# A change to a kernel

A Trainium2 kernel in Tile. Each change is traced through the code before it is run; then its result is given, and at the end why.

## The inputs

From the reference program:

~~~python
D_MODEL = 2048
BATCH = 1
SEQ = 256
DEPTH = 2
HEAD_DIM = 128
N_HEADS = D_MODEL // HEAD_DIM
BRANCH_WIDTH = N_HEADS * HEAD_DIM
DSWA_PATTERNS = ((128, 1), (512, 4), (2048, 16))
N_GROUPS = 3
DSWA_QBLOCK = 128
MOBA_BLOCK = 256
MOBA_TOPK = 3
MOBA_QCHUNK = 16
N_MIXERS = 2
N_A = (DEPTH + 1) // 2
N_B = DEPTH // 2
A_IN_WIDTH = (3 * N_GROUPS + 1) * BRANCH_WIDTH
B_IN_WIDTH = 4 * BRANCH_WIDTH
EPS = 1e-6
NEG = -1e30
kernel_name = "hybrid_dilated_moba_adaln_trunk"
_drawn_inputs = setup_inputs
def setup_inputs(seed: int = 0) -> dict:
    key = jax.random.key(seed)
    ks = jax.random.split(key, 10)
    f32 = jnp.float32
    x = jax.random.normal(ks[0], (BATCH, SEQ, D_MODEL), f32)
    c = jax.random.normal(ks[1], (BATCH, D_MODEL), f32)
    norm_w = 1.0 + 0.02 * jax.random.normal(ks[2], (DEPTH, D_MODEL), f32)
    mod_w = jax.random.normal(ks[3], (DEPTH, D_MODEL, 3 * D_MODEL), f32) * (0.5 * D_MODEL ** -0.5)
    mod_b = 0.02 * jax.random.normal(ks[4], (DEPTH, 3 * D_MODEL), f32)
    a_w_in = jax.random.normal(ks[5], (N_A, D_MODEL, A_IN_WIDTH), f32) * D_MODEL ** -0.5
    a_w_out = jax.random.normal(ks[6], (N_A, BRANCH_WIDTH, D_MODEL), f32) * BRANCH_WIDTH ** -0.5
    b_w_in = jax.random.normal(ks[7], (N_B, D_MODEL, B_IN_WIDTH), f32) * D_MODEL ** -0.5
    b_w_out = jax.random.normal(ks[8], (N_B, BRANCH_WIDTH, D_MODEL), f32) * BRANCH_WIDTH ** -0.5
    final_norm_w = 1.0 + 0.02 * jax.random.normal(ks[9], (D_MODEL,), f32)
    return {"x": x, "c": c, "norm_w": norm_w, "mod_w": mod_w, "mod_b": mod_b,
            "a_w_in": a_w_in, "a_w_out": a_w_out, "b_w_in": b_w_in, "b_w_out": b_w_out,
            "final_norm_w": final_norm_w}
def setup_inputs(seed=0):
    import zlib
    import numpy as np
    out = dict(_drawn_inputs(seed))
    spreads = {}
    factors = {'norm_w': 8.0, 'mod_b': 4.903, 'final_norm_w': 2.791}
    for name, (base, spread) in spreads.items():
        noise = np.random.default_rng([zlib.crc32(name.encode()), seed]).standard_normal(out[name].shape)
        drawn = base * np.exp(spread * noise) if base else spread * noise
        out[name] = __import__('jax').numpy.asarray(drawn.astype(out[name].dtype))
    for name, factor in factors.items():
        out[name] = (out[name] * factor).astype(out[name].dtype)
    return out
~~~

## The kernel

This version passes the check below.

~~~python
import math
from contextlib import ExitStack
import numpy as np
import concourse.bass as bass
import concourse.tile as tile
from concourse import mybir
from concourse.masks import make_identity
from concourse._compat import with_exitstack
F32 = mybir.dt.float32
F32R = mybir.dt.float32r
AF = mybir.ActivationFunctionType
ALU = mybir.AluOpType
AX = mybir.AxisListType
P = 128
S = 256
D = 2048
KC = D // P
H = 16
DH = 128
EPS = 1e-6
SCALE = DH ** -0.5
GC = 512
NB = 4
SLOPES = [2.0 ** (-8.0 * (i + 1) / H) for i in range(H)]
MASKED = -1.0e33
def distance_masks():
    m = np.arange(P)
    def block(tq, tk, rule):
        d = (2 * m[:, None] + tq) - (2 * m[None, :] + tk)
        return np.where(rule(d), -d.astype(np.float32), np.float32(MASKED)).astype(np.float32)
    near = lambda d: (d >= 0) & (d <= 128)
    every = lambda n: (lambda d: (d >= 0) & (d % n == 0))
    causal = lambda d: d >= 0
    cols = [block(0, 0, near), block(0, 1, near), block(0, 0, every(4)), block(0, 0, every(16)),
            block(1, 0, near), block(1, 1, near)]
    cols += [block(tq, tk, causal) for tq in range(2) for tk in range(2)]
    return np.ascontiguousarray(np.concatenate(cols, axis=1))
@with_exitstack
def trunk_kernel(ctx: ExitStack, tc: tile.TileContext, x, c, norm_w, mod_w, mod_b, a_w_in, a_w_out,
                 b_w_in, b_w_out, final_norm_w, dmask, out):
    nc = tc.nc
    pool = lambda name, bufs, **k: ctx.enter_context(tc.tile_pool(name=name, bufs=bufs, **k))
    const = pool("const", 1)
    hpool = pool("hpool", 1)
    ypool = pool("ypool", 1)
    rawp = pool("rawp", 5)
    wp = pool("wp", NB)
    tp = pool("tp", 3)
    ptp = pool("ptp", 2)
    tmpp = pool("tmpp", 1)
    maccp = pool("maccp", 2)
    small = pool("small", 4)
    actp = pool("actp", 1)
    PS = bass.MemoryType.PSUM
    ps_acc = pool("ps_acc", 2, space=PS)
    ps_s = pool("ps_s", 1, space=PS)
    ps_t = pool("ps_t", 1, space=PS)
    ps_o = pool("ps_o", 1, space=PS)
    ps_y = pool("ps_y", 1, space=PS)
    ctx.enter_context(tc.manual_schedule())
    x_v = x[0].rearrange("(m a) d -> m a d", a=2)
    out_v = out[0].rearrange("(m a) d -> m a d", a=2)
    xnT = [ypool.tile([P, 8, S], F32, name=f"xnT{i}", tag=f"y{i}") for i in range(2)]
    xin = [ypool.tile([P, D], F32, name=f"xin{i}", tag=f"y{2 + i}") for i in range(2)]
    rows = tp.tile([P, 512], F32, name="t")
    rows_c, rows_n, rows_b, cs = rows[:KC, 0:P], rows[:2 * KC, P:2 * P], rows[:96, 2 * P:3 * P], rows[:KC, 3 * P:]
    nc.scalar.dma_start(rows_c, c.rearrange("o (k p) -> (o k) p", p=P))
    nc.scalar.dma_start(rows_n, norm_w.rearrange("l (k p) -> (l k) p", p=P))
    nc.scalar.dma_start(rows_b, mod_b.rearrange("l (k p) -> (l k) p", p=P))
    gate = const.tile([P, D], F32, name="gate")
    dm = const.tile([P, 10 * P], F32, name="dm")
    ident = const.tile([P, P], F32, name="ident")
    make_identity(nc, ident)
    ones = const.tile([P, P], F32, name="ones")
    nc.gpsimd.memset(ones, 1.0)
    nhalf = const.tile([P, 2], F32, name="nhalf")
    nc.gpsimd.memset(nhalf, -0.5)
    ccT = const.tile([P, KC], F32, name="ccT")
    nwT = const.tile([P, 2 * KC], F32, name="nwT")
    mbT = const.tile([P, 96], F32, name="mbT")
    abB = const.tile([P, 2 * KC], F32, name="abB")
    ssp = const.tile([P, 8], F32, name="ssp")
    nc.scalar.activation(cs, rows_c, AF.Silu)
    pst = ps_t.tile([P, 512], F32, name="pst", tag="t")
    nc.tensor.transpose(pst[:, 0:KC], cs, ident[:KC, :KC])
    nc.vector.tensor_copy(ccT, pst[:, 0:KC])
    psn = ps_y.tile([P, 512], F32, name="py", tag="yt")
    nc.tensor.transpose(psn[:, 16:48], rows_n, ident[:32, :32])
    nc.tensor.transpose(psn[:, 48:144], rows_b, ident[:96, :96])
    nc.vector.tensor_copy(nwT, psn[:, 16:48])
    nc.vector.tensor_copy(mbT, psn[:, 48:144])
    for l in range(2):
        m1 = mbT[:, 48 * l + 16:48 * l + 32]
        nc.vector.tensor_scalar(m1, m1, 1.0, None, op0=ALU.add)
    slots = {}
    def slot(i, name, dtype=F32):
        if i < 12:
            return actp.tile([P, 1024], dtype, name=name, tag=f"a{i}")
        y = 2 + (i - 12) // 2
        if i % 2 == 0:
            slots[y] = ypool.tile([P, 2048], F32, name=f"ext{y}", tag=f"y{y}")
        return slots[y][:, (i % 2) * 1024:(i % 2 + 1) * 1024]
    def mac(acc, raw, kc, first):
        if first:
            nc.vector.tensor_scalar(acc, raw, ccT[:, kc:kc + 1], None, op0=ALU.mult)
        else:
            nc.vector.scalar_tensor_tensor(acc, raw, ccT[:, kc:kc + 1], acc, op0=ALU.mult, op1=ALU.add)
    STRIPS = [1, 2, 2, 2, 1]
    strip_acc = {}
    start_ps = ps_t.tile([P, 512], F32, name="pst", tag="t")
    start_acc = maccp.tile([P, 1024], F32, name="macc", tag="macc")
    def start_unit(u):
        part, i = 1 - u // 4, u % 4
        raw = rawp.tile([P, 4, 256], F32, name="raw", tag="raw")
        src = mod_w[0, i * 512:(i + 1) * 512, part * D:part * D + 256]
        nc.sync.dma_start(raw, src.rearrange("(c p) n -> p c n", p=P))
        for k in range(4):
            kc = 4 * i + k
            if u < 4 or u > 5:
                mac(start_acc[:, part * 256:(part + 1) * 256], raw[:, k], kc, (u, k) in ((0, 0), (6, 0)))
                continue
            for b in range(2):
                nc.tensor.matmul(start_ps[:, b:b + 1], raw[:, k, b * P:(b + 1) * P], ccT[:, kc:kc + 1],
                                 start=u == 4 and k == 0 and b == 0, stop=False, skip_group_check=True)
    def start_sums():
        for n in (2, 3, 0, 1):
            nc.tensor.matmul(start_ps[:, n:n + 1], start_acc[:, n * P:(n + 1) * P], ones[:, 0:1], start=False,
                             stop=True, skip_group_check=True)
        return start_ps
    def strip_unit(s, u):
        w = 256 * STRIPS[s]
        n = 1024 // w
        part, i = divmod(u, KC // n)
        if u == 0:
            strip_acc[s] = maccp.tile([P, 1024], F32, name="macc", tag="macc")
        raw = rawp.tile([P, n, w], F32, name="raw", tag="raw")
        n0 = part * D + sum(STRIPS[:s]) * 256
        nc.sync.dma_start(raw, mod_w[0, i * n * P:(i + 1) * n * P, n0:n0 + w].rearrange("(c p) n -> p c n", p=P))
        for k in range(n):
            mac(strip_acc[s][:, part * w:(part + 1) * w], raw[:, k], i * n + k, i == 0 and k == 0)
    piece_acc = {}
    def piece_unit(layer, part, half, kc):
        key = (layer, part, half)
        if kc == 0:
            piece_acc[key] = maccp.tile([P, 1024], F32, name="macc", tag="macc")
        raw = rawp.tile([P, 1024], F32, name="raw", tag="raw")
        n0 = part * D + half * 1024
        nc.sync.dma_start(raw, mod_w[layer, kc * P:(kc + 1) * P, n0:n0 + 1024])
        mac(piece_acc[key], raw, kc, kc == 0)
    def column_sums(acc, n):
        pc = ps_t.tile([P, 512], F32, name="pst", tag="t")
        for b in range(n):
            nc.tensor.matmul(pc[:, b:b + 1], acc[:, b * P:(b + 1) * P], ones[:, 0:1], start=True, stop=True)
        return pc
    def gate_end(layer, half, n):
        pg = ps_t.tile([P, 512], F32, name="pst", tag="t")
        nc.tensor.matmul(pg, ones, piece_acc[layer, 2, half][:, n * 512:(n + 1) * 512], start=True, stop=True)
        g = gate[:, half * 1024 + n * 512:half * 1024 + (n + 1) * 512]
        nc.vector.tensor_tensor(g, g, pg, op=ALU.add)
    def piece_end(layer, part, half):
        pc = column_sums(piece_acc[layer, part, half], 8)
        k0 = half * 8
        mb = mbT[:, 48 + part * 16 + k0:48 + part * 16 + k0 + 8]
        dst = abB[:, part * 16 + k0:part * 16 + k0 + 8]
        nc.vector.tensor_tensor(dst, pc[:, 0:8], mb, op=ALU.add)
        if part == 1:
            nc.vector.tensor_tensor(dst, dst, nwT[:, 16 + k0:16 + k0 + 8], op=ALU.mult)
    def add_piece(i0, i1, layer, part, half):
        for kc in range(KC):
            at(i0 + kc * (i1 - i0) // KC, piece_unit, layer, part, half, kc)
        if part == 2:
            at(i1 + 4, gate_end, layer, half, 0)
            at(i1 + 5, gate_end, layer, half, 1)
        else:
            at(i1 + 4, piece_end, layer, part, half)
    def load_gate(layer):
        row = mod_b[layer:layer + 1, 2 * D:3 * D]
        nc.gpsimd.dma_start(gate, row.to_broadcast([P, D]))
    def rstd_of(ss, n):
        r = small.tile([P, 2], F32, name="rstd")
        nc.gpsimd.tensor_scalar(r[:, :n], ss, 1.0 / D, EPS, op0=ALU.mult, op1=ALU.add)
        nc.gpsimd.tensor_tensor(r[:, :n], r[:, :n], nhalf[:, :n], op=ALU.pow)
        return r
    def split(dst, src):
        hi = dst[:, :, 0]
        nc.scalar.activation(hi, src, AF.Copy)
        nc.vector.tensor_tensor(dst[:, :, 1], src, hi.bitcast(F32), op=ALU.subtract)
    start_r = []
    def start_rstd(tt):
        nc.sync.dma_start(xin[tt], x_v[:, tt])
        ss = small.tile([P, 2], F32, name="ss0")
        sq = tmpp.tile([P, 1024], F32, name="sq", tag="tmp")
        for i in range(2):
            nc.scalar.activation(sq, xin[tt][:, i * 1024:(i + 1) * 1024], AF.Square, accum_out=ss[:, i:i + 1])
        st = small.tile([P, 1], F32, name="ss1")
        nc.gpsimd.tensor_tensor(st, ss[:, 0:1], ss[:, 1:2], op=ALU.add)
        start_r.append(rstd_of(st, 1))
    def start_scale(g, tt):
        xc = xin[tt][:, g * 512:(g + 1) * 512]
        nc.scalar.activation(xc, xc, AF.Copy, scale=start_r[tt][:, 0:1])
    def start_transpose(g, tt):
        pt = (ps_s, ps_o)[tt].tile([P, 512], F32, name="pxt", tag="so"[tt])
        for b in range(4):
            k = 4 * g + b
            nc.tensor.transpose(pt[:, b * P:(b + 1) * P], xin[tt][:, k * P:(k + 1) * P], ident)
        nc.scalar.activation(xnT[g // 2][:, 4 * (g % 2):4 * (g % 2) + 4, tt * P:(tt + 1) * P],
                             pt.rearrange("p (k t) -> p k t", k=4), AF.Copy)
    hA = hpool.tile([P, KC, 2, S], F32R, name="hA", tag="h")
    def strip_end(s):
        n = 2 * STRIPS[s]
        k0 = 2 * sum(STRIPS[:s])
        pc = column_sums(strip_acc[s], 2 * n) if s else start_sums()
        ab = small.tile([P, 8], F32, name="ab")
        nc.vector.tensor_tensor(ab[:, 4:4 + n], pc[:, n:2 * n], mbT[:, 16 + k0:16 + k0 + n], op=ALU.add)
        nc.vector.tensor_tensor(ab[:, 4:4 + n], ab[:, 4:4 + n], nwT[:, k0:k0 + n], op=ALU.mult)
        nc.vector.tensor_tensor(ab[:, 0:n], pc[:, 0:n], mbT[:, k0:k0 + n], op=ALU.add)
        hf = tmpp.tile([P, 4, S], F32, name="hf", tag="tmp")
        for b in range(n):
            k = k0 + b
            src = xnT[k // 8][:, k % 8]
            nc.scalar.activation(hA[:, k, 0], src, AF.Identity, scale=ab[:, 4 + b:5 + b], bias=ab[:, b:b + 1])
            nc.vector.tensor_scalar(hf[:, b], src, ab[:, 4 + b:5 + b], ab[:, b:b + 1], op0=ALU.mult, op1=ALU.add)
            nc.vector.tensor_tensor(hA[:, k, 1], hf[:, b], hA[:, k, 0].bitcast(F32), op=ALU.subtract)
    def moving(ps, st, kcs, w, tts, first, last):
        wh, wl = w
        for tt in tts:
            for i, kc in enumerate(kcs):
                o = ps[:, tt * GC:(tt + 1) * GC]
                hi, lo = (st(kc)[:, n, tt * P:(tt + 1) * P] for n in range(2))
                f, l = first and i == 0, last and i == len(kcs) - 1
                nc.tensor.matmul(o, hi, wh[:, i], start=f, stop=False, skip_group_check=True)
                nc.tensor.matmul(o, hi, wl[:, i], start=False, stop=False, skip_group_check=True)
                nc.tensor.matmul(o, lo, wh[:, i], start=False, stop=l, skip_group_check=True)
    def stationary(ps, st, kcs, w, first, last):
        wh, wl = w
        for h in range(4):
            o = ps[:, h * S:(h + 1) * S]
            for i, kc in enumerate(kcs):
                f, l = first and i == 0 and h % 2 == 0, last and i == len(kcs) - 1
                hi, lo = st(kc)[:, 0, :], st(kc)[:, 1, :]
                wc = slice(h * P, (h + 1) * P)
                nc.tensor.matmul(o, wh[:, i, wc], hi, start=f, stop=False, skip_group_check=True)
                nc.tensor.matmul(o, wh[:, i, wc], lo, start=False, stop=False, skip_group_check=True)
                nc.tensor.matmul(o, wl[:, i, wc], hi, start=False, stop=l, skip_group_check=True)
    units, steps, tasks, first_tasks, conv = [], [], {}, {}, {}
    def add_unit(w, u, n0, hold=None, after=-1):
        src = w[u * 256:(u + 1) * 256, n0:n0 + GC].rearrange("(c p) n -> p c n", p=P)
        units.append({"src": src, "hold": hold, "after": after, "first": None, "last": None})
        return len(units) - 1
    def add_step(n, pe):
        i = len(steps)
        steps.append((n, pe))
        if units[n]["first"] is None:
            units[n]["first"] = i
        units[n]["last"] = i
        return i
    def at(i, f, *a):
        tasks.setdefault(i, []).append((f, a))
    def at_once(i, f, *a):
        first_tasks.setdefault(i, []).append((f, a))
    to_finish = []
    def convert(n):
        raw = rawp.tile([P, 2, GC], F32, name="raw", tag="raw")
        nc.sync.dma_start(raw, units[n]["src"])
        if units[n]["hold"] is None:
            wh = wp.tile([P, 2, GC], F32R, name="wh")
            wl = wp.tile([P, 2, GC], F32R, name="wl")
        else:
            wh, wl = (slot(i, "held", F32R).rearrange("p (c n) -> p c n", c=2) for i in units[n]["hold"])
        nc.scalar.activation(wh, raw, AF.Copy)
        to_finish.append((raw, wh, wl))
        conv[n] = (wh, wl)
    def finish_converts():
        for raw, wh, wl in to_finish:
            nc.vector.tensor_tensor(wl, raw, wh.bitcast(F32), op=ALU.subtract)
        to_finish.clear()
    def plan_conversions():
        ring, held, e, plan = [], {}, -1, {}
        for n, u in enumerate(units):
            if u["hold"] is None:
                free = max(u["after"], units[ring[-NB]]["last"] if len(ring) >= NB else -1)
                ring.append(n)
            else:
                free = max(u["after"], held.get(u["hold"][0], -1))
                held[u["hold"][0]] = u["last"]
            e = max(e, free, u["first"] - 8)
            plan.setdefault(e, []).append(n)
        return plan
    groups = {}
    def group_ps(key):
        if key not in groups:
            groups[key] = ps_acc.tile([P, 1024], F32, name="acc", tag="acc")
        return groups[key]
    act = {}
    ys = {}
    def act_of(l, j, p):
        if (l, j, p) not in act:
            act[l, j, p] = slot(slot_of(l, j, p), f"act{l}{j}{p}")
        return act[l, j, p]
    def heads_of(l, j, p):
        return act[l, j, p].rearrange("p (h t) -> p h t", h=4)
    def tokens_of(l, j, p, hh):
        return act[l, j, p].rearrange("p (a n) -> p a n", a=2)[:, :, hh * P:(hh + 1) * P]
    def y_of(l, j):
        if (l, j) not in ys:
            ys[l, j] = ypool.tile([P, 4, 2, S], F32R, name=f"y{l}{j}", tag=f"y{j}")
        return ys[l, j]
    def bias_exp(ps, dmc, slope, n, t, l):
        w = 512 // n
        nc.vector.scalar_tensor_tensor(t, dmc, slope / SCALE, ps, op0=ALU.mult, op1=ALU.add)
        m = small.tile([P, 2], F32, name="m")
        nc.vector.tensor_reduce(m[:, :n], t.rearrange("p (n w) -> p n w", n=n), axis=AX.X, op=ALU.max)
        nm = small.tile([P, 2], F32, name="nm")
        nc.vector.tensor_scalar(nm[:, :n], m[:, :n], -SCALE, None, op0=ALU.mult)
        for i in range(n):
            nc.scalar.activation(t[:, i * w:(i + 1) * w], t[:, i * w:(i + 1) * w], AF.Exp, bias=nm[:, i:i + 1],
                                 scale=SCALE, accum_out=l[:, i:i + 1])
    def transpose_p(t):
        pt = ps_t.tile([P, 512], F32, name="pst", tag="t")
        for b in range(4):
            nc.tensor.transpose(pt[:, b * P:(b + 1) * P], t[:, b * P:(b + 1) * P], ident)
        pT = ptp.tile([P, 4, P], F32, name="pT")
        nc.scalar.activation(pT, pt.rearrange("p (b q) -> p b q", b=4), AF.Copy)
        return pT
    def item_a(j, hh, tt, base, offsets):
        st = {}
        head = 4 * j + hh
        tok = slice(tt * P, (tt + 1) * P)
        blocks = [(0, slice(0, S)), (1, tok), (2, tok)]
        order = blocks if tt == 0 else blocks[1:] + blocks[:1]
        def s0():
            ps = ps_s.tile([P, 512], F32, name="pss", tag="s")
            n = 0
            for g, ks in order:
                w = ks.stop - ks.start
                nc.tensor.matmul(ps[:, n:n + w], heads_of("A", j, f"q{g}")[:, hh, tok],
                                 heads_of("A", j, f"k{g}")[:, hh, ks], start=True, stop=True)
                n += w
            st["t"] = tp.tile([P, 512], F32, name="t")
            st["l"] = small.tile([P, 2], F32, name="l", bufs=8)
            bias_exp(ps, dm[:, 256 * tt:256 * tt + 512], SLOPES[head], 1, st["t"], st["l"])
        def s1():
            st["pT"] = transpose_p(st["t"])
        def s2():
            po = ps_o.tile([P, 512], F32, name="po", tag="o")
            vs = []
            for g, ks in order:
                vs += [tokens_of("A", j, f"v{g}", hh)[:, a] for a in ((0, 1) if g == 0 else (tt,))]
            for n, vv in enumerate(vs):
                nc.tensor.matmul(po[:, 0:P], st["pT"][:, n], vv, start=n == 0, stop=n == 3)
            rl = small.tile([P, 2], F32, name="rl")
            nc.vector.reciprocal(rl[:, 0:1], st["l"][:, 0:1])
            st["y"] = small.tile([P, 2, P], F32, name="ysb", bufs=3)
            nc.vector.scalar_tensor_tensor(st["y"][:, 0], po[:, 0:P], rl[:, 0:1], tokens_of("A", j, "z", hh)[:, tt],
                                           op0=ALU.mult, op1=ALU.mult)
        def s3():
            py = ps_y.tile([P, 512], F32, name="py", tag="yt")
            nc.tensor.transpose(py[:, 0:P], st["y"][:, 0], ident)
            split(y_of("A", j)[:, hh:hh + 1, :, tok], py[:, None, 0:P])
        for n, f in zip(offsets, (s0, s1, s2, s3)):
            at(base + n, f)
    def item_b(j, hh, base, offsets):
        st = {}
        head = 4 * j + hh
        def s0():
            ps = ps_s.tile([P, 512], F32, name="pss", tag="s")
            for tt in range(2):
                nc.tensor.matmul(ps[:, tt * S:(tt + 1) * S], heads_of("B", j, "q")[:, hh, tt * P:(tt + 1) * P],
                                 heads_of("B", j, "k")[:, hh], start=True, stop=True)
            st["t"] = tp.tile([P, 512], F32, name="t")
            st["l"] = small.tile([P, 2], F32, name="l", bufs=8)
            bias_exp(ps, dm[:, 768:1280], SLOPES[head], 2, st["t"], st["l"])
        def s1():
            st["pT"] = transpose_p(st["t"])
        def s2():
            v, z = tokens_of("B", j, "v", hh), tokens_of("B", j, "z", hh)
            po = ps_o.tile([P, 512], F32, name="po", tag="o")
            for tt in range(2):
                for a in range(2):
                    nc.tensor.matmul(po[:, tt * P:(tt + 1) * P], st["pT"][:, 2 * tt + a], v[:, a],
                                     start=a == 0, stop=a == 1)
            rl = small.tile([P, 2], F32, name="rl")
            nc.vector.reciprocal(rl, st["l"])
            st["y"] = small.tile([P, 2, P], F32, name="ysb", bufs=3)
            for tt in range(2):
                nc.vector.scalar_tensor_tensor(st["y"][:, tt], po[:, tt * P:(tt + 1) * P], rl[:, tt:tt + 1],
                                               z[:, tt], op0=ALU.mult, op1=ALU.mult)
        def s3():
            py = ps_y.tile([P, 512], F32, name="py", tag="yt")
            for tt in range(2):
                nc.tensor.transpose(py[:, tt * P:(tt + 1) * P], st["y"][:, tt], ident)
            split(y_of("B", j)[:, hh:hh + 1], py[:, None, 0:S])
        for n, f in zip(offsets, (s0, s1, s2, s3)):
            at(base + n, f)
    PARTS = ["v0", "v1", "v2", "z", "q0", "k0", "q1", "k1", "q2", "k2"]
    PARTS_B = ["v", "z", "q", "k"]
    COL = {"z": 9}
    for g in range(3):
        COL[f"q{g}"], COL[f"k{g}"], COL[f"v{g}"] = 3 * g, 3 * g + 1, 3 * g + 2
    COL_B = {"q": 0, "k": 1, "v": 2, "z": 3}
    SLOTS_A = [list(range(10)), [10, 11, 12, 13, 14, 15, 0, 1, 2, 3],
               [4, 5, 6, 7, 8, 9, 10, 11, 0, 1], [2, 3, 4, 5, 6, 7, 8, 9, 10, 11]]
    XI = [0, 1, 2, 3]
    HOLD = [(4, 5), (6, 7), (8, 9), (10, 11)]
    EARLY = 6
    def slot_of(l, j, p):
        return SLOTS_A[j][PARTS.index(p)] if l == "A" else 4 + (4 * j + PARTS_B.index(p)) % 8
    wA, wB = a_w_in[0], b_w_in[0]
    st_a = lambda kc: hA[:, kc]
    def product(p, key, st, n, u, first, last):
        def pe():
            kcs = (2 * u, 2 * u + 1)
            if p[0] in "qk":
                stationary(group_ps(key), st, kcs, conv[n], first, last)
            else:
                moving(group_ps(key), st, kcs, conv[n], (0, 1), first, last)
        return add_step(n, pe)
    def evac_partial(key, s):
        _, l, j, p = key
        dst, ps = act_of(l, j, p), groups[key]
        if s == 0:
            nc.scalar.activation(dst, ps, AF.Copy)
        else:
            nc.vector.tensor_tensor(dst, dst, ps, op=ALU.add)
    def evac(l, j, p):
        nc.scalar.activation(act_of(l, j, p), groups[l, j, p], AF.Silu if p[0] == "z" else AF.Copy)
    def silu_in_place(l, j, p):
        nc.scalar.activation(act[l, j, p], act[l, j, p], AF.Silu)
    first_parts = [(0, p) for p in PARTS] + [(1, p) for p in PARTS[:EARLY]]
    u0 = 0
    for s, width in enumerate(STRIPS):
        i0 = len(steps)
        for j, p in first_parts:
            for u in range(u0, u0 + width):
                n = add_unit(wA, u, COL[p] * D + j * GC)
                i = product(p, (s, "A", j, p), st_a, n, u, u == u0, u == u0 + width - 1)
            at_once(i, evac_partial, (s, "A", j, p), s)
            if s == len(STRIPS) - 1 and p == "z":
                at(i + 1, silu_in_place, "A", j, p)
        u0 += width
        if s < len(STRIPS) - 1:
            loads = 8 * STRIPS[s + 1]
            for t in range(loads):
                at(i0 + t * (len(steps) - i0 - 5) // loads, strip_unit, s + 1, t)
            at(len(steps) - 3, strip_end, s + 1)
    first_end = len(steps)
    for i in range(6):
        at(2 * i, start_scale, 1 + i // 2, i % 2)
        at(2 * i + 2, start_transpose, 1 + i // 2, i % 2)
    for j in range(1, 4):
        i0 = len(steps)
        for i in range(8):
            base = i0 + i if j == 1 else i0 + 1 + 2 * i
            item_a(j - 1, i // 2, i % 2, base, (0, 2, 4, 6))
        for n, p in enumerate(PARTS[EARLY:] if j == 1 else PARTS):
            for u in range(8):
                m = add_unit(wA, u, COL[p] * D + j * GC)
                i = product(p, ("A", j, p), st_a, m, u, u == 0, u == 7)
            at_once(i + 6 if j == 1 and n == 0 else i, evac, "A", j, p)
    at(first_end - 60, load_gate, 0)
    at(first_end - 50, lambda: nc.gpsimd.dma_start(dm, dmask))
    pieces = [(0, 2, 0), (0, 2, 1), (1, 0, 0), (1, 0, 1), (1, 1, 0), (1, 1, 1)]
    span = (first_end + 16, len(steps) - 8)
    for n, piece in enumerate(pieces):
        add_piece(*(span[0] + (n + k) * (span[1] - span[0]) // len(pieces) for k in range(2)), *piece)
    def out_steps(l, w, epilogue, hold):
        w = w[0]
        st = lambda kc: ys[l, kc // 4][:, kc % 4]
        def step(g, u, n=None, tts=(0, 1)):
            n = add_unit(w, u, g * GC) if n is None else n
            def pe():
                moving(group_ps(("o", l, g)), st, (2 * u, 2 * u + 1), conv[n], tts, u == 0, u == 7)
            return add_step(n, pe)
        b0 = len(steps)
        for g in range(2):
            for u in range(6):
                step(g, u)
        for u in (6, 7):
            for g in range(2):
                i = step(g, u)
                if u == 7:
                    at_once(i, epilogue, g, (0, 1))
        for u in range(8):
            i = step(2, u)
        at_once(i, epilogue, 2, (0, 1))
        both = 0 if hold else 4
        for u in range(both):
            step(3, u)
        ns = {u: add_unit(w, u, 3 * GC, HOLD[u] if hold and u < 4 else None, b0 + 12 if hold else -1) for u in range(both, 8)}
        for u in range(both, 8):
            mid = step(3, u, ns[u], (0,))
        at_once(mid, epilogue, 3, (0,))
        for u in range(both, 8):
            i = step(3, u, ns[u], (1,))
        at_once(i, epilogue, 3, (1,))
        return b0, mid, i
    X = {}
    def load_x(g):
        X[g] = slot(XI[g], f"x{g}").rearrange("p (a n) -> p a n", a=2)
        nc.gpsimd.dma_start(X[g], x_v[:, :, g * GC:(g + 1) * GC])
    def epilogue(l):
        def f(g, tts):
            ps = groups["o", l, g].rearrange("p (a n) -> p a n", a=2)
            tmp = tmpp.tile([P, 2, GC], F32, name="tmp", tag="tmp")
            for tt in tts:
                nc.vector.tensor_tensor(tmp[:, tt], ps[:, tt], gate[:, g * GC:(g + 1) * GC], op=ALU.mult)
            for tt in tts:
                nc.vector.tensor_tensor(X[g][:, tt], X[g][:, tt], tmp[:, tt], op=ALU.add)
                nc.scalar.activation(tmp[:, tt], X[g][:, tt], AF.Square,
                                     accum_out=ssp[:, tt * 4 + g:tt * 4 + g + 1])
        return f
    def total_rstd(tt):
        st = small.tile([P, 1], F32, name="ss1")
        nc.vector.tensor_reduce(st, ssp[:, tt * 4:tt * 4 + 4], axis=AX.X, op=ALU.add)
        return rstd_of(st, 1)
    b0, mid, last = out_steps("A", a_w_out, epilogue("A"), True)
    for i in range(8):
        item_a(3, i // 2, i % 2, b0 + i, (0, 2, 4, 6))
    at(b0 - 10, load_x, 0)
    at(b0 - 10, load_x, 1)
    at(b0 + 12, load_x, 2)
    at(b0 + 12, load_x, 3)
    hB_box = []
    rB, hfB = {}, {}
    def norm_b(tt):
        r = total_rstd(tt)
        rB[tt] = small.tile([P, P], F32, name="diag", bufs=2)
        nc.scalar.activation(rB[tt], ident, AF.Copy, scale=r[:, 0:1])
    def norm_transpose(tt, g):
        if not hB_box:
            hB_box.append(hpool.tile([P, KC, 2, S], F32R, name="hB", tag="h"))
        pt = (ps_s, ps_o)[g % 2].tile([P, 512], F32, name="pxt", tag="so"[g % 2])
        for b in range(4):
            nc.tensor.matmul(pt[:, b * P:(b + 1) * P], X[g][:, tt, b * P:(b + 1) * P], rB[tt], start=True, stop=True)
        hf = tp.tile([P, 4, P], F32, name="t")
        hs = tmpp.tile([P, 2, P], F32, name="hs", tag="tmp")
        n = 3 - g % 2
        for b in range(4):
            k = 4 * g + b
            src, a, s = pt[:, b * P:(b + 1) * P], abB[:, 16 + k:17 + k], abB[:, k:k + 1]
            if b < n:
                nc.vector.tensor_scalar(hf[:, b], src, a, s, op0=ALU.mult, op1=ALU.add)
            else:
                nc.scalar.activation(hs[:, b - n], src, AF.Identity, scale=a, bias=s)
        hfB[tt, g] = (n, hf[:, :n], hs[:, :4 - n])
    def norm_split(tt, g):
        n, hf, hs = hfB[tt, g]
        split(hB_box[0][:, 4 * g:4 * g + n, :, tt * P:(tt + 1) * P], hf)
        split(hB_box[0][:, 4 * g + n:4 * g + 4, :, tt * P:(tt + 1) * P], hs)
    for tt, i in enumerate((mid, last)):
        at_once(i, norm_b, tt)
        for g, n in enumerate((4, 5, 6, 8)):
            at_once(i + n, norm_transpose, tt, g)
            at(i + n, norm_split, tt, g)
    st_b = lambda kc: hB_box[0][:, kc]
    for j in range(4):
        i0 = len(steps)
        if j:
            for i in range(4):
                item_b(j - 1, i, i0 + 1 + 4 * i, (0, 2, 4, 6))
        for p in PARTS_B:
            col = COL_B[p] * D + j * GC
            if j == 0 and p == "v":
                ns = [add_unit(wB, u, col, HOLD[u] if u < 4 else None)
                      for u in range(8)]
                for tt in range(2):
                    for u, n in enumerate(ns):
                        def pe(n=n, u=u, tt=tt, key=("B", j, p)):
                            moving(group_ps(key), st_b, (2 * u, 2 * u + 1), conv[n], (tt,), u == 0, u == 7)
                        i = add_step(n, pe)
            else:
                for u in range(8):
                    i = product(p, ("B", j, p), st_b, add_unit(wB, u, col), u, u == 0, u == 7)
            at_once(i, evac, "B", j, p)
        if j == 0:
            at(i0, load_gate, 1)
        if j in (1, 2):
            add_piece(i0, i0 + 32, 1, 2, j - 1)
    b0, mid, last = out_steps("B", b_w_out, epilogue("B"), False)
    for i in range(4):
        item_b(3, i, b0 + 2 * i, (0, 2, 4, 6))
    fw = []
    def load_fw():
        for i in range(2):
            fw.append(slot(4 + i, f"fw{i}"))
            nc.gpsimd.dma_start(fw[i], final_norm_w[None, i * 1024:(i + 1) * 1024].to_broadcast([P, 1024]))
    at(b0, load_fw)
    def times_fw(g, tt):
        f = fw[g // 2][:, (g % 2) * GC:(g % 2 + 1) * GC]
        nc.vector.tensor_tensor(X[g][:, tt], X[g][:, tt], f, op=ALU.mult)
    def finish(tt):
        r = total_rstd(tt)
        for g in range(4):
            o = X[g][:, tt]
            if g == 3:
                f = fw[1][:, GC:]
                nc.vector.scalar_tensor_tensor(o, o, r[:, 0:1], f, op0=ALU.mult, op1=ALU.mult)
            elif g == 1:
                nc.scalar.activation(o, o, AF.Copy, scale=r[:, 0:1])
            else:
                nc.vector.tensor_scalar(o, o, r[:, 0:1], None, op0=ALU.mult)
            (nc.scalar if g % 2 else nc.sync).dma_start(out_v[:, tt, g * GC:(g + 1) * GC], o)
    for n in range(6):
        at(mid - 5 + n, times_fw, n // 2, n % 2)
    at_once(mid, finish, 0)
    at_once(last, finish, 1)
    plan = plan_conversions()
    for u in range(8):
        start_unit(u)
        if u in (1, 2):
            start_rstd(u - 1)
        if u == 6:
            for tt in range(2):
                start_scale(0, tt)
                start_transpose(0, tt)
    strip_end(0)
    for n in plan.get(-1, []):
        convert(n)
    finish_converts()
    for i, (n, pe) in enumerate(steps):
        pe()
        for f, a in first_tasks.get(i, []):
            f(*a)
        finish_converts()
        for m in plan.get(i, []):
            convert(m)
        for f, a in tasks.get(i, []):
            f(*a)
_INS = ["x", "c", "norm_w", "mod_w", "mod_b", "a_w_in", "a_w_out", "b_w_in", "b_w_out", "final_norm_w"]
_OUTS = [((1, S, D), "float32")]
def kernel(**inputs):
    import numpy as _np
    import concourse.bacc as _bacc
    import concourse.tile as _tile
    from concourse import mybir as _mybir
    from concourse.bass_utils import run_bass_kernel_spmd as _run
    nc = _bacc.Bacc("TRN2", target_bir_lowering=False, num_devices=1)
    arrays, args = {}, []
    given = {name: _np.ascontiguousarray(inputs[name]) for name in _INS}
    given["dmask"] = distance_masks()
    for name, a in given.items():
        arrays[f"in_{name}_dram"] = a
        args.append(nc.dram_tensor(f"in_{name}_dram", a.shape, _mybir.dt.from_np(a.dtype), kind="ExternalInput").ap())
    for i, (shape, dtype) in enumerate(_OUTS):
        dt = _mybir.dt.from_np(_np.dtype(dtype))
        args.append(nc.dram_tensor(f"out_{i}_dram", shape, dt, kind="ExternalOutput").ap())
    with _tile.TileContext(nc) as tc:
        trunk_kernel(tc, *args)
    r = _run(nc, [arrays], core_ids=[0])
    return r.results[0]["out_0_dram"]
~~~

## The check

Each version is built for the chip and then run in the instruction-level simulator with its race detector on. The run must end, and the outputs must be finite and agree with the reference within bounds. A version can fail by a data race, a semaphore race, a deadlock, NaN or inf, wrong values, a read of memory that it has not written, or a refusal by the build. The simulator fills memory that was never written with NaN and refuses most reads of bytes that still belong to an earlier tile. Tile gives a tile its slot at its first write; tiles of one tag take their slots in the order in which the code first writes them, while other ready work may be reordered; a deadlock over slots is found when the kernel is built.

## Change 1, to the kernel above

~~~diff
--- before.py
+++ after.py
@@ -84,14 +84,15 @@
     pst = ps_t.tile([P, 512], F32, name="pst", tag="t")
     nc.tensor.transpose(pst[:, 0:KC], cs, ident[:KC, :KC])
     nc.vector.tensor_copy(ccT, pst[:, 0:KC])
-    psn = ps_y.tile([P, 512], F32, name="py", tag="yt")
-    nc.tensor.transpose(psn[:, 16:48], rows_n, ident[:32, :32])
-    nc.tensor.transpose(psn[:, 48:144], rows_b, ident[:96, :96])
-    nc.vector.tensor_copy(nwT, psn[:, 16:48])
-    nc.vector.tensor_copy(mbT, psn[:, 48:144])
-    for l in range(2):
-        m1 = mbT[:, 48 * l + 16:48 * l + 32]
-        nc.vector.tensor_scalar(m1, m1, 1.0, None, op0=ALU.add)
+    def start_rows():
+        psn = ps_y.tile([P, 512], F32, name="py", tag="yt")
+        nc.tensor.transpose(psn[:, 16:48], rows_n, ident[:32, :32])
+        nc.tensor.transpose(psn[:, 48:144], rows_b, ident[:96, :96])
+        nc.vector.tensor_copy(nwT, psn[:, 16:48])
+        nc.vector.tensor_copy(mbT, psn[:, 48:144])
+        for l in range(2):
+            m1 = mbT[:, 48 * l + 16:48 * l + 32]
+            nc.vector.tensor_scalar(m1, m1, 1.0, None, op0=ALU.add)
     slots = {}
     def slot(i, name, dtype=F32):
         if i < 12:
@@ -116,17 +117,16 @@
         nc.sync.dma_start(raw, src.rearrange("(c p) n -> p c n", p=P))
         for k in range(4):
             kc = 4 * i + k
-            if u < 4 or u > 5:
+            if u < 4 or 8 <= kc < 14:
                 mac(start_acc[:, part * 256:(part + 1) * 256], raw[:, k], kc, (u, k) in ((0, 0), (6, 0)))
                 continue
             for b in range(2):
                 nc.tensor.matmul(start_ps[:, b:b + 1], raw[:, k, b * P:(b + 1) * P], ccT[:, kc:kc + 1],
                                  start=u == 4 and k == 0 and b == 0, stop=False, skip_group_check=True)
-    def start_sums():
-        for n in (2, 3, 0, 1):
+    def start_sums(ns):
+        for n in ns:
             nc.tensor.matmul(start_ps[:, n:n + 1], start_acc[:, n * P:(n + 1) * P], ones[:, 0:1], start=False,
                              stop=True, skip_group_check=True)
-        return start_ps
     def strip_unit(s, u):
         w = 256 * STRIPS[s]
         n = 1024 // w
@@ -175,7 +175,7 @@
             at(i1 + 4, piece_end, layer, part, half)
     def load_gate(layer):
         row = mod_b[layer:layer + 1, 2 * D:3 * D]
-        nc.gpsimd.dma_start(gate, row.to_broadcast([P, D]))
+        (nc.gpsimd if layer else nc.sync).dma_start(gate, row.to_broadcast([P, D]))
     def rstd_of(ss, n):
         r = small.tile([P, 2], F32, name="rstd")
         nc.gpsimd.tensor_scalar(r[:, :n], ss, 1.0 / D, EPS, op0=ALU.mult, op1=ALU.add)
@@ -209,7 +209,7 @@
     def strip_end(s):
         n = 2 * STRIPS[s]
         k0 = 2 * sum(STRIPS[:s])
-        pc = column_sums(strip_acc[s], 2 * n) if s else start_sums()
+        pc = column_sums(strip_acc[s], 2 * n) if s else start_ps
         ab = small.tile([P, 8], F32, name="ab")
         nc.vector.tensor_tensor(ab[:, 4:4 + n], pc[:, n:2 * n], mbT[:, 16 + k0:16 + k0 + n], op=ALU.add)
         nc.vector.tensor_tensor(ab[:, 4:4 + n], ab[:, 4:4 + n], nwT[:, k0:k0 + n], op=ALU.mult)
@@ -305,7 +305,8 @@
         if (l, j) not in ys:
             ys[l, j] = ypool.tile([P, 4, 2, S], F32R, name=f"y{l}{j}", tag=f"y{j}")
         return ys[l, j]
-    def bias_exp(ps, dmc, slope, n, t, l):
+    def bias_exp(ps, dmc, slope, n, t):
+        l = small.tile([P, 2], F32, name="l", bufs=8)
         w = 512 // n
         nc.vector.scalar_tensor_tensor(t, dmc, slope / SCALE, ps, op0=ALU.mult, op1=ALU.add)
         m = small.tile([P, 2], F32, name="m")
@@ -315,6 +316,14 @@
         for i in range(n):
             nc.scalar.activation(t[:, i * w:(i + 1) * w], t[:, i * w:(i + 1) * w], AF.Exp, bias=nm[:, i:i + 1],
                                  scale=SCALE, accum_out=l[:, i:i + 1])
+        return l
+    def normalize(t, l, n):
+        w = 512 // n
+        rl = small.tile([P, 2], F32, name="rl")
+        nc.vector.reciprocal(rl[:, :n], l[:, :n])
+        for i in range(n):
+            nc.vector.tensor_scalar(t[:, i * w:(i + 1) * w], t[:, i * w:(i + 1) * w], rl[:, i:i + 1], None,
+                                    op0=ALU.mult)
     def transpose_p(t):
         pt = ps_t.tile([P, 512], F32, name="pst", tag="t")
         for b in range(4):
@@ -337,26 +346,21 @@
                                  heads_of("A", j, f"k{g}")[:, hh, ks], start=True, stop=True)
                 n += w
             st["t"] = tp.tile([P, 512], F32, name="t")
-            st["l"] = small.tile([P, 2], F32, name="l", bufs=8)
-            bias_exp(ps, dm[:, 256 * tt:256 * tt + 512], SLOPES[head], 1, st["t"], st["l"])
+            st["l"] = bias_exp(ps, dm[:, 256 * tt:256 * tt + 512], SLOPES[head], 1, st["t"])
         def s1():
+            normalize(st["t"], st["l"], 1)
+        def s2():
             st["pT"] = transpose_p(st["t"])
-        def s2():
+        def s3():
             po = ps_o.tile([P, 512], F32, name="po", tag="o")
             vs = []
             for g, ks in order:
                 vs += [tokens_of("A", j, f"v{g}", hh)[:, a] for a in ((0, 1) if g == 0 else (tt,))]
             for n, vv in enumerate(vs):
-                nc.tensor.matmul(po[:, 0:P], st["pT"][:, n], vv, start=n == 0, stop=n == 3)
-            rl = small.tile([P, 2], F32, name="rl")
-            nc.vector.reciprocal(rl[:, 0:1], st["l"][:, 0:1])
-            st["y"] = small.tile([P, 2, P], F32, name="ysb", bufs=3)
-            nc.vector.scalar_tensor_tensor(st["y"][:, 0], po[:, 0:P], rl[:, 0:1], tokens_of("A", j, "z", hh)[:, tt],
-                                           op0=ALU.mult, op1=ALU.mult)
-        def s3():
-            py = ps_y.tile([P, 512], F32, name="py", tag="yt")
-            nc.tensor.transpose(py[:, 0:P], st["y"][:, 0], ident)
-            split(y_of("A", j)[:, hh:hh + 1, :, tok], py[:, None, 0:P])
+                nc.tensor.matmul(po[:, 0:P], vv, st["pT"][:, n], start=n == 0, stop=n == 3)
+            y = small.tile([P, S], F32, name="ysb", bufs=2)
+            nc.vector.tensor_tensor(y[:, 0:P], po[:, 0:P], heads_of("A", j, "z")[:, hh, tok], op=ALU.mult)
+            split(y_of("A", j)[:, hh:hh + 1, :, tok], y[:, None, 0:P])
         for n, f in zip(offsets, (s0, s1, s2, s3)):
             at(base + n, f)
     def item_b(j, hh, base, offsets):
@@ -368,28 +372,21 @@
                 nc.tensor.matmul(ps[:, tt * S:(tt + 1) * S], heads_of("B", j, "q")[:, hh, tt * P:(tt + 1) * P],
                                  heads_of("B", j, "k")[:, hh], start=True, stop=True)
             st["t"] = tp.tile([P, 512], F32, name="t")
-            st["l"] = small.tile([P, 2], F32, name="l", bufs=8)
-            bias_exp(ps, dm[:, 768:1280], SLOPES[head], 2, st["t"], st["l"])
+            st["l"] = bias_exp(ps, dm[:, 768:1280], SLOPES[head], 2, st["t"])
         def s1():
+            normalize(st["t"], st["l"], 2)
+        def s2():
             st["pT"] = transpose_p(st["t"])
-        def s2():
-            v, z = tokens_of("B", j, "v", hh), tokens_of("B", j, "z", hh)
+        def s3():
+            v = tokens_of("B", j, "v", hh)
             po = ps_o.tile([P, 512], F32, name="po", tag="o")
             for tt in range(2):
                 for a in range(2):
-                    nc.tensor.matmul(po[:, tt * P:(tt + 1) * P], st["pT"][:, 2 * tt + a], v[:, a],
+                    nc.tensor.matmul(po[:, tt * P:(tt + 1) * P], v[:, a], st["pT"][:, 2 * tt + a],
                                      start=a == 0, stop=a == 1)
-            rl = small.tile([P, 2], F32, name="rl")
-            nc.vector.reciprocal(rl, st["l"])
-            st["y"] = small.tile([P, 2, P], F32, name="ysb", bufs=3)
-            for tt in range(2):
-                nc.vector.scalar_tensor_tensor(st["y"][:, tt], po[:, tt * P:(tt + 1) * P], rl[:, tt:tt + 1],
-                                               z[:, tt], op0=ALU.mult, op1=ALU.mult)
-        def s3():
-            py = ps_y.tile([P, 512], F32, name="py", tag="yt")
-            for tt in range(2):
-                nc.tensor.transpose(py[:, tt * P:(tt + 1) * P], st["y"][:, tt], ident)
-            split(y_of("B", j)[:, hh:hh + 1], py[:, None, 0:S])
+            y = small.tile([P, S], F32, name="ysb", bufs=2)
+            nc.vector.tensor_tensor(y, po[:, 0:S], heads_of("B", j, "z")[:, hh], op=ALU.mult)
+            split(y_of("B", j)[:, hh:hh + 1], y[:, None])
         for n, f in zip(offsets, (s0, s1, s2, s3)):
             at(base + n, f)
     PARTS = ["v0", "v1", "v2", "z", "q0", "k0", "q1", "k1", "q2", "k2"]
@@ -410,7 +407,7 @@
     def product(p, key, st, n, u, first, last):
         def pe():
             kcs = (2 * u, 2 * u + 1)
-            if p[0] in "qk":
+            if p[0] != "v":
                 stationary(group_ps(key), st, kcs, conv[n], first, last)
             else:
                 moving(group_ps(key), st, kcs, conv[n], (0, 1), first, last)
@@ -444,21 +441,22 @@
                 at(i0 + t * (len(steps) - i0 - 5) // loads, strip_unit, s + 1, t)
             at(len(steps) - 3, strip_end, s + 1)
     first_end = len(steps)
-    for i in range(6):
-        at(2 * i, start_scale, 1 + i // 2, i % 2)
-        at(2 * i + 2, start_transpose, 1 + i // 2, i % 2)
+    for g, i in ((1, 4), (2, 18), (3, 50)):
+        for tt in range(2):
+            at(i + 3 * tt, start_scale, g, tt)
+            at(i + 3 * tt + 2, start_transpose, g, tt)
     for j in range(1, 4):
         i0 = len(steps)
         for i in range(8):
             base = i0 + i if j == 1 else i0 + 1 + 2 * i
-            item_a(j - 1, i // 2, i % 2, base, (0, 2, 4, 6))
+            item_a(j - 1, i // 2, i % 2, base, (0, 1, 2, 4))
         for n, p in enumerate(PARTS[EARLY:] if j == 1 else PARTS):
             for u in range(8):
                 m = add_unit(wA, u, COL[p] * D + j * GC)
                 i = product(p, ("A", j, p), st_a, m, u, u == 0, u == 7)
             at_once(i + 6 if j == 1 and n == 0 else i, evac, "A", j, p)
     at(first_end - 60, load_gate, 0)
-    at(first_end - 50, lambda: nc.gpsimd.dma_start(dm, dmask))
+    at(first_end - 50, lambda: nc.sync.dma_start(dm, dmask))
     pieces = [(0, 2, 0), (0, 2, 1), (1, 0, 0), (1, 0, 1), (1, 1, 0), (1, 1, 1)]
     span = (first_end + 16, len(steps) - 8)
     for n, piece in enumerate(pieces):
@@ -515,7 +513,7 @@
         return rstd_of(st, 1)
     b0, mid, last = out_steps("A", a_w_out, epilogue("A"), True)
     for i in range(8):
-        item_a(3, i // 2, i % 2, b0 + i, (0, 2, 4, 6))
+        item_a(3, i // 2, i % 2, b0 + i, (0, 1, 2, 4))
     at(b0 - 10, load_x, 0)
     at(b0 - 10, load_x, 1)
     at(b0 + 12, load_x, 2)
@@ -557,7 +555,7 @@
         i0 = len(steps)
         if j:
             for i in range(4):
-                item_b(j - 1, i, i0 + 1 + 4 * i, (0, 2, 4, 6))
+                item_b(j - 1, i, i0 + 1 + 4 * i, (0, 1, 2, 4))
         for p in PARTS_B:
             col = COL_B[p] * D + j * GC
             if j == 0 and p == "v":
@@ -578,7 +576,7 @@
             add_piece(i0, i0 + 32, 1, 2, j - 1)
     b0, mid, last = out_steps("B", b_w_out, epilogue("B"), False)
     for i in range(4):
-        item_b(3, i, b0 + 2 * i, (0, 2, 4, 6))
+        item_b(3, i, b0 + 2 * i, (0, 1, 2, 4))
     fw = []
     def load_fw():
         for i in range(2):
@@ -609,12 +607,20 @@
         start_unit(u)
         if u in (1, 2):
             start_rstd(u - 1)
-        if u == 6:
-            for tt in range(2):
-                start_scale(0, tt)
-                start_transpose(0, tt)
+            start_scale(0, u - 1)
+        if u == 3:
+            start_transpose(0, 0)
+        if u == 5:
+            start_transpose(0, 1)
+            start_rows()
+            start_sums((2, 3))
+    early = plan.pop(-1)
+    for n in early[:2]:
+        convert(n)
+    finish_converts()
+    start_sums((0, 1))
     strip_end(0)
-    for n in plan.get(-1, []):
+    for n in early[2:]:
         convert(n)
     finish_converts()
     for i, (n, pe) in enumerate(steps):
~~~

### Trace

1. Hunks in order.
 - `start_rows`: the row transposes into `psn` (pool `ps_y`, tag `yt`) and the copies to `nwT`, `mbT` become a function.
 - `start_unit`: the mac/matmul choice becomes `if u < 4 or 8 <= kc < 14`; `start_sums(ns)` takes column numbers and returns nothing.
 - `load_gate`: layer 0 uses the sync queue. `strip_end`: takes `start_ps` itself.
 - `bias_exp` allocates and returns `l`; a new `normalize` scales `t` in SBUF.
 - `item_a`, `item_b`: the probabilities are normalized before their transpose, the value product is turned round, `ysb` becomes [P, S] with 2 buffers, and the final transpose goes.
 - `product`: z joins the stationary form.
 - `start_scale`/`start_transpose` for groups 1 to 3 move to steps (4, 18, 50) + 3·tt. Buffers: `xin` (tags `y2`, `y3`), `xnT`, PSUM tags `s`, `o`.
 - Item offsets become (0, 1, 2, 4); the `dm` load goes to sync.
 - The prologue is reordered, with `early = plan.pop(-1)` split in two.

2. `start_rows`. Who fills `nwT`, `mbT` before their first read? It is called after u=5, and the first reader is `strip_end(0)`, after u=7. `rows` holds a slot of `tp` tag `t`, whose next tile comes from an item at `first_end` or later. `ident` and the loads precede. `psn` is now the only `yt` tile. Closed by the call `start_rows()` standing before `strip_end(0)`.

3. `start_unit` by hand. u=0..3: part 1, kc 0..15, macs into `start_acc[:, 256:512]`, first at (0,0). u=4: part 0, kc 0..3, matmuls into `start_ps[:, 0:2]`, `start=True` only at k=0, b=0. u=5: kc 4..7, matmuls. u=6: kc 8..11, macs into `start_acc[:, 0:256]`, first at (6,0). u=7: kc 12, 13 macs, kc 14, 15 matmuls. All 16 chunks of both parts appear once.

4. Does `start_sums((2, 3))`, issued after u=5, upset the open accumulation? The Trainium skill's PSUM page says that `first_mm` clears the bits of the whole bank and that a later write without it overwrites where the bit is clear and adds where it is set. The clear happened at u=4, so columns 2 and 3 are overwritten; columns 0 and 1 keep their bits, and u=7 plus `start_sums((0, 1))` add. `start_acc[:, 256:512]` is complete after u=3, and `[:, 0:256]` after u=7. No `start=True` reaches that bank in between, because `start_transpose` uses `ps_s` and `ps_o`, and `psn` lies in `ps_y`. The sums are right.

5. Early conversions. Units 0 to 3 fall at e = -1 (NB = 4, `first` below 8); unit 4 needs `units[0]["last"]` = 0. So `early` has four entries, split 2 + 2, each followed by `finish_converts`. `plan.pop(-1)` finds its key. `rawp` has 5 slots and each raw is consumed by instructions already issued. Closed.

6. Prologue scale. `start_rstd(u - 1)` appends `start_r[tt]` just before `start_scale(0, u - 1)` reads it; the Square passes over `xin[tt]` precede on ACT. Transposes at u=3 and u=5 follow their scales. In order.

7. Items. `t` is [query, key], so `rl` per partition is the right normalizer. With `vv` [key, dh] as lhsT and `pT[:, n]` [key, query] as rhs, the product is [dh, query]. z is now stationary, so `heads_of("A", j, "z")[:, hh, tok]` is [dh, tokens]; shapes agree, and `split` writes `y` in the same layout as before. In `tensor_tensor(y, po, z)` one input is PSUM and one SBUF, which is legal. `t` lives from base to base+2, against 3 `tp` slots with one item per step at most. `rl[:, i:i+1]` is written by `reciprocal` before its read. The group B form is the same with two halves. Closed.

8. `dm` and `gate` on sync: both are `const` tiles with no earlier writer or reader that would block the queue, and the first readers, the items from `first_end` and `gate_end` later, come after. Closed.

9. The moved `start_scale`/`start_transpose`. First, is `xnT` ready for each `strip_end`? Strip 0 has 16 steps, so `strip_end(1)` runs at 13 and reads k=2..5; group 1 transposes sit at 6 and 9. Strip 1 covers steps 16..47, so `strip_end(2)` at 45 reads k=6..9; group 2 is at 20 and 23. `strip_end(3)` at 77 reads k=10..13; group 3 is at 52 and 55. The data is in time.

10. Second, how long does `xin` now live, and who wants its slots? `xin[0]` has tag `y2`, `xin[1]` has tag `y3`, in `ypool = pool("ypool", 1)`: one slot per tag. Their last reads are now `start_transpose(3, 0)` at step 52 and `start_transpose(3, 1)` at 55, where they used to be at 10 and 12.

11. The rivals: `slot(i)` for i ≥ 12 makes `ypool.tile(..., tag=f"y{y}")` with y = 2 + (i - 12) // 2. `SLOTS_A[1]` begins 10, 11, 12, 13, 14, 15. `first_parts` is ten j=0 parts, then v0, v1, v2, z, q0, k0 of j=1. In strip 0 each part has one unit, so part index equals step index: (1, v2) is step 12 and takes slot 12, hence `ext2` with tag `y2`; (1, q0) is step 14 and takes slot 14, tag `y3`. The write is in `evac_partial` with s=0: `nc.scalar.activation(dst, ps, AF.Copy)`, run by `at_once` at step 12.

12. So the ACT copy of step 12 must wait until `xin[0]` is released. That release needs `start_scale(2, 0)` at 18 and `start_scale(3, 0)` at 50, both ACT instructions emitted after the waiting copy, and the transposes at 20 and 52. The previous schedule put the last `xin[0]` read at 10 and the last `xin[1]` read at 12, just ahead of 12 and 14.

13. Can the later work overtake? The kernel enters `tc.manual_schedule()`, whose body is not printed; its name and the step-by-step placement point to emitted order being kept. With the emitted order kept, nothing on ACT passes the blocked copy. PE also stalls: `ps_acc` has two slots, and the groups of steps 12 and 13 fill them, so step 14's product waits for the step 12 evacuation, ahead of the transposes at 20. If ready work could be reordered, the `xin` chain, which depends on neither, might slip ahead; that is the sole escape.

14. Weighing: arithmetic, layouts and PSUM bits hold. The fault is the slot cycle on `y2`: `ext2`'s first write waits for `xin[0]`, whose remaining readers stand behind it in the same queue. No memory is read wrongly, as the slot is withheld rather than overwritten. The forecast is a deadlock over slots, found when the kernel is built.

Verdict before the run: it deadlocks (chance of passing: 7 in 100).

### Result

The version deadlocked.

~~~text
DeadlockException: Deadlock detected!
Tile ext2_701 (needed by I-702, InstActivation from kernel.py::419) is waiting for a slot of tag 'y2' of pool 'ypool' (bufs=1); all of that tag's slots are held by xin0_107.
Tile acc_767 (needed by I-768, InstMatmult from kernel.py::242) is waiting for a slot of tag 'acc' (without tag= or offset=, a tile's tag is its name) of pool 'ps_acc' (bufs=2); all of that tag's slots are held by acc_688, acc_709.
Tile raw_852 (needed by I-853, InstDMACopy from kernel.py::138) is waiting for a slot of tag 'raw' (without tag= or offset=, a tile's tag is its name) of pool 'rawp' (bufs=5); all of that tag's slots are held by raw_704, raw_736, raw_795, raw_827, raw_846.
If the tiles on a line above must be live at the same time, raise bufs= for their tag or give some of them another tag.
  line 653, in kernel: with _tile.TileContext(nc) as tc:
~~~

## Trying a fix

Steps 10 to 13 found it. `ext2_701`, needed by the Activation of `evac_partial`, waits for tag `y2` (`bufs=1`), held by `xin0_107`; the last readers of `xin0` stand at steps 50 and 52, behind step 12. The `acc` and `raw` lines follow from it. The repair tried here finishes `xin` before steps 12 and 14.

~~~diff
--- before.py
+++ after.py
@@ -442,8 +442,8 @@
             at(len(steps) - 3, strip_end, s + 1)
     first_end = len(steps)
-    for g, i in ((1, 4), (2, 18), (3, 50)):
+    for g, i in ((1, 0), (2, 4), (3, 8)):
         for tt in range(2):
-            at(i + 3 * tt, start_scale, g, tt)
-            at(i + 3 * tt + 2, start_transpose, g, tt)
+            at(i + 2 * tt, start_scale, g, tt)
+            at(i + 2 * tt + 2, start_transpose, g, tt)
     for j in range(1, 4):
         i0 = len(steps)
~~~

The last transpose of `xin[0]` now falls at step 10 and that of `xin[1]` at step 12, ahead of the first writes of `ext2` at 12 and `ext3` at 14. The groups alternate between `ps_s` and `ps_o`, and `xnT` is filled before every `strip_end`. The remaining risk is a fault that the build error hid, in the turned value product, the stationary z or the split column sums; their layouts and slot lives hold on recount. Chance of passing: 91 in 100.

The patched version passed the check.

The run confirms that the moved work closes the slot fault and shows no second one; the patched version was not run on a chip. The patch cures the fault but restores the old steps 0 to 12 exactly, giving up the later spread of groups 1 to 3. "The groups alternate between `ps_s` and `ps_o`" is false: `(ps_s, ps_o)[tt]` chooses by `tt`. With the emitted order kept, a spread past steps 12 and 14 would need room for `xin` and slots 12 to 15 on different tags or for a second buffer for tags `y2` and `y3`, or later first writes of those slots.

## Why change 1 failed

The deciding rule is that a new tile of a one-buffer tag gets its slot only after every use of the tile before it, so those uses have to be able to run without the new tile's first write. It comes from the build's message and `ypool = pool("ypool", 1)`. Before the change the order protected these lines: the last transposes of `xin[0]` and `xin[1]` stood at steps 10 and 12, ahead of the first writes at 12 and 14.

On a chip. The build stops while the instructions are being ordered, so no program exists and nothing reaches a chip.

The trace in hindsight. Steps 10 to 12 decided it: they named the tag, the holder, the waiting copy and the late readers. The step numbers come from the code, not from the message. Step 13 also foresaw the wait for an `acc` slot.

Step 13 rested on the unprinted body of `manual_schedule()` and left reordering as "the sole escape". The result settles that doubt: no reordering freed `y2`. The `y3` pair stood in the same relation, with its write at 14 and the last read at 55, but the message does not list it. Step 14 puts all the remaining readers in the waiting copy's queue. Only the scales are there; the transposes are on TensorE, behind the product that waits for an `acc` slot. The patched version frees both tags in time, and its pass bears out what the trace found of the sums, the items and the layouts in steps 4 and 7.

To carry over. When a change delays reads of a tile that shares a one-buffer tag, find the step of the next tile's first write on that tag and check that every remaining use of the old tile can run without it. Emitting those uses before that write, as the patch does, is enough. A use emitted after it must not wait for it, either through data or slots or behind it in an engine's queue.
